# A change to a kernel

A Trainium2 kernel in raw Bass. Each change is traced through the code before it is run; then its result is given, and at the end why.

## The inputs

From the reference program:

~~~python
D_MODEL = 1024
BATCH = 1
SEQ = 512
DEPTH = 2
GRID_W = 64
CTX_LEN = 256
HEAD_DIM = 64
ATT_HEADS = (D_MODEL // 2) // HEAD_DIM
ATT_KV_HEADS = ATT_HEADS // 4
ATT_GROUP = ATT_HEADS // ATT_KV_HEADS
ATT_WIDTH = ATT_HEADS * HEAD_DIM
KV_WIDTH = ATT_KV_HEADS * HEAD_DIM
WINDOW = 128
BLOCK = 128
ROPE_BASE = 10000.0
RWKV_HEADS = (D_MODEL // 2) // HEAD_DIM
RWKV_WIDTH = RWKV_HEADS * HEAD_DIM
DECAY_LORA = 64
ICLR_LORA = 64
GATE_LORA = 128
MLP_HIDDEN = 4 * D_MODEL
N_EVEN = (DEPTH + 1) // 2
N_ODD = DEPTH // 2
NORM_EPS = 1e-6
GN_EPS = 64e-5
ATT_SPLITS = (ATT_WIDTH, KV_WIDTH, KV_WIDTH)
RWKV_SPLITS = (RWKV_WIDTH, RWKV_WIDTH, RWKV_WIDTH, DECAY_LORA, DECAY_LORA, ICLR_LORA, ICLR_LORA, GATE_LORA)
ATT_IN_WIDTH = ATT_WIDTH + 2 * KV_WIDTH
RWKV_IN_WIDTH = 3 * RWKV_WIDTH + 2 * DECAY_LORA + 2 * ICLR_LORA + GATE_LORA
AB_IN_WIDTH = ATT_IN_WIDTH + RWKV_IN_WIDTH
MIX_WIDTH = ATT_WIDTH + RWKV_WIDTH
F32 = jnp.float32
_drawn_inputs = setup_inputs
def setup_inputs(seed: int = 0) -> dict:
    key = jax.random.key(seed)
    ks = jax.random.split(key, 26)
    D = D_MODEL
    def nrm(k, shape, s):
        return jax.random.normal(k, shape, F32) * s
    return {
        'x': nrm(ks[0], (BATCH, SEQ, D), 1.0),
        'c': nrm(ks[1], (BATCH, D), 1.0),
        'ctx': nrm(ks[2], (BATCH, CTX_LEN, D), 1.0),
        'c_ctx': nrm(ks[3], (D,), 1.0),
        'mod_w': nrm(ks[4], (DEPTH, D, 6 * D), 0.5 * D ** -0.5),
        'mod_b': nrm(ks[5], (DEPTH, 6 * D), 0.02),
        'norm_g': 1.0 + nrm(ks[6], (DEPTH, 4, D), 0.02),
        'mlp_w1': nrm(ks[7], (DEPTH, D, MLP_HIDDEN), D ** -0.5),
        'mlp_w2': nrm(ks[8], (DEPTH, MLP_HIDDEN, D), MLP_HIDDEN ** -0.5),
        'ab_w_in': nrm(ks[9], (N_EVEN, D, AB_IN_WIDTH), D ** -0.5),
        'ab_w_out': nrm(ks[10], (N_EVEN, MIX_WIDTH, D), MIX_WIDTH ** -0.5),
        'att_sink': nrm(ks[11], (N_EVEN, ATT_HEADS), 0.5),
        'rwkv_mu': jax.random.uniform(ks[12], (N_EVEN, RWKV_IN_WIDTH), F32, 0.0, 1.0),
        'rwkv_w0': nrm(ks[13], (N_EVEN, 2, RWKV_WIDTH), 0.5),
        'rwkv_w2': nrm(ks[14], (N_EVEN, 2, DECAY_LORA, RWKV_WIDTH), 0.5 * DECAY_LORA ** -0.5),
        'rwkv_a0': nrm(ks[15], (N_EVEN, 2, RWKV_WIDTH), 0.5),
        'rwkv_a2': nrm(ks[16], (N_EVEN, 2, ICLR_LORA, RWKV_WIDTH), 0.5 * ICLR_LORA ** -0.5),
        'rwkv_g2': nrm(ks[17], (N_EVEN, GATE_LORA, RWKV_WIDTH), GATE_LORA ** -0.5),
        'rwkv_kk': 0.85 + nrm(ks[18], (N_EVEN, RWKV_WIDTH), 0.05),
        'rwkv_ka': 1.0 + nrm(ks[19], (N_EVEN, RWKV_WIDTH), 0.05),
        'rwkv_rk': nrm(ks[20], (N_EVEN, RWKV_HEADS, HEAD_DIM), 0.1),
        'rwkv_ln_w': 1.0 + nrm(ks[21], (N_EVEN, RWKV_WIDTH), 0.02),
        'rwkv_ln_b': nrm(ks[22], (N_EVEN, RWKV_WIDTH), 0.02),
        'conv_w_in': nrm(ks[23], (N_ODD, D, 3 * D), D ** -0.5),
        'conv_w': nrm(ks[24], (N_ODD, 3, D), 3.0 ** -0.5),
        'conv_w_out': nrm(ks[25], (N_ODD, D, D), D ** -0.5),
    }
def setup_inputs(seed=0):
    import zlib
    import numpy as np
    out = dict(_drawn_inputs(seed))
    spreads = {}
    factors = {'norm_g': 2.715,
     'att_sink': 64.0,
     'rwkv_w2': 2.894,
     'rwkv_kk': 61.21,
     'rwkv_ka': 2.758,
     'rwkv_ln_w': 38.814,
     'rwkv_ln_b': 34.924}
    for name, (base, spread) in spreads.items():
        noise = np.random.default_rng([zlib.crc32(name.encode()), seed]).standard_normal(out[name].shape)
        drawn = base * np.exp(spread * noise) if base else spread * noise
        out[name] = __import__('jax').numpy.asarray(drawn.astype(out[name].dtype))
    for name, factor in factors.items():
        out[name] = (out[name] * factor).astype(out[name].dtype)
    return out
~~~

## The kernel

This version passes the check below. Parts that the changes do not touch are left out, as marked.

~~~python
# ... lines 1 to 8 stand in the diff
    for name, n in table:
        out[name] = (at, n)
        at += n
    return out, at
def _constants(np, T, C, table):
# ... lines 14 to 24 left out
    out["cos"], out["sin"] = np.cos(ang), np.sin(ang)
    out["band_lo"] = np.where(c >= r, 0.0, -1e30)
# ... lines 27 to 35 stand in the diff
    from contextlib import ExitStack
    import concourse.bass as bass
# ... lines 38 to 40 left out
    MUL, ADD, SUB, MAX, MIN = ALU.mult, ALU.add, ALU.subtract, ALU.max, ALU.min
    P = 128
    T = A["x"].shape[2]
    C = A["ctx"].shape[2]
    KT = A["x"].shape[1]
    N = C + T
    D = KT * P
    EPS, GN_EPS = 1e-6, 64e-5
    DECAY = 0.6065306597126334
    HD = 64
    PAIRS = 4
    Q = 64
    G = 2 * N // P
    GD = N // P
# ... lines 55 to 67 left out
    def sb(stack, name, shape, dt=F32):
        return stack.enter_context(nc.sbuf_tensor(own(name), shape, dt))
# ... lines 70 to 96 left out
    def bank(i, lo=0, hi=512):
        return psum[i // 2][:, (i % 2) * 512 + lo:(i % 2) * 512 + hi]
    def K(name, lo=0, hi=None):
        a, n = cst_at[name]
        return cst[:, a + lo:a + (n if hi is None else hi)]
# ... lines 102 to 104 left out
    def R(name, lo=0, hi=None):
# ... lines 106 to 118 left out
        for _ in range(n):
            nc.tensor.matmul(out[:, 0:width], K("ones"), cst[:, 0:width], start=True, stop=True)
    TG = T // P
    def token_sums(pe, src, out, start, stop, groups=TG):
        for g in range(groups):
            last = nc.tensor.matmul(out[:, g:g + 1], src[:, g * P:(g + 1) * P], K("ones", 0, 1), start=start, stop=stop)
# ... lines 125 to 127 left out
            last = nc.tensor.matmul(out[:, g * P:(g + 1) * P], cols[:, g:g + 1].to_broadcast([P, P]), K("ident"),
                                    start=True, stop=True)
# ... lines 130 to 174 left out
    vT = mixed_in[:, 0:PAIRS * N].rearrange("p (a n) -> p a n", n=N)
    lora = mixed_in[:, PAIRS * N:(PAIRS + 2) * N].rearrange("p (a n) -> p a n", n=N)
    gT = mixed_in[:, (PAIRS + 2) * N:]
    lw = sb(mix, "lw", [P, PAIRS, 2, P])
# ... lines 179 to 185 left out
    both = ((lambda s, m: 2 * (2 * s + m), (C, N)), (lambda s, m: 2 * (2 * s + m) + 1, (0, C)))
# ... lines 187 to 198 left out
        S = sems(until_rwkv, "const_in", "x_in", "cst_in", "csig", "cs_ready", "eps_ready", "early_used", "rows_ready", "folded",
                 "mod_ready", "sq_ready", "sq_used", "acc_ready", "ssum_done", "total_ready", "root_ready", "inv_ready",
                 "rst_done", "hf_ready", "hs_ready", "hhi_ready", "h_even", "h_odd", "dve_chain")
# ... lines 202 to 356 left out
    xs = x[:].rearrange("p k t -> p (k t)")
    key_rot, key_swap, rope0, rope1 = xs[:, 0:N], xs[:, N:2 * N], xs[:, 3 * N:3 * N + T], xs[:, 3 * N + T:3 * N + 2 * T]
    vtok = xs[:, 2 * N:3 * N].rearrange("p (g c) -> p g c", c=P)
    neg_sink = small[:, 32:40]
# ... lines 361 to 367 stand in the diff
    NP = len(PIECES)
    LORA_BANK = (1, 2, 3, 4, 5, 6, 7, 1)
    sigma = [raw[kind][:].rearrange("p k m -> p (k m)")[:, 0:2 * N].rearrange("p (d n) -> p d n", d=2) for kind in range(2)]
# ... lines 371 to 385 stand in the diff
        return ((ap[:, 0:N], 0, N),) if d == 0 else ((ap[:, 0:C][:, ::-1], 0, C), (ap[:, C:N][:, ::-1], C, N))
    Q_AT, K_AT, SUM_AT, INV_AT = S_IN + 2, S_IN + 5, S_IN + 7, (S_IN + 8, S_IN + 9)
    with ExitStack() as st:
# ... lines 389 to 392 left out
        S = sems(until_rwkv, "csa_in", "later_in", "swap_in", "mus_ready", "pad_ready", "pad_used", "mixed", "rot_done", "roped",
                 "vt_done", "tanh_ready", "ksq_ready", "ksum_done", "kroot_ready", "kinv_ready", "kspread", "knormed", "dve_chain")
# ... lines 395 to 405 left out
        with nc.Block() as block:
# ... lines 407 to 422 left out
            def _(pe):
# ... lines 424 to 437 left out
                def lora_pieces():
                    pe.wait_ge(later_in, 16 * PAIRS)
                    pe.wait_ge(tile_free[(S_MOD - 2) % 2][1], nth(S_MOD - 2))
                    pe.wait_ge(tanh_ready, 1)
                    for i, (kind, seg, d) in enumerate(PIECES):
                        if i == 3:
                            pe.wait_ge(knormed, PAIRS)
                        if i == 4:
                            pe.wait_ge(mixed, 14)
                        if i == NP - 1:
                            pe.wait_ge(sig_ready, 1)
                        lo, hi = SEG[seg]
                        r = slice(d * HD, (d + 1) * HD)
                        nc.tensor.matmul(bank(LORA_BANK[i], 0, hi - lo), lw[r, 0, kind, :], lora[r, kind, lo:hi],
                                         start=True, stop=True).then_inc(lora_done, 1)
# ... lines 453 to 506 left out
            def _(act):
# ... lines 508 to 518 left out
                for n in range(S_IN, S_MOD):
# ... lines 520 to 522 left out
                    for m in range(2):
# ... lines 524 to 536 left out
                        else:
# ... lines 538 to 546 left out
                            for lo, hi in segs:
                                i = nc.scalar.activation(d[:, lo - first:hi - first], acc(n, m, lo, hi), ACT.Copy,
                                                         scale=mus[:, 0, j:j + 1])
# ... lines 550 to 561 left out
            def _(dve):
# ... lines 563 to 574 left out
                for j in range(15):
# ... lines 576 to 591 left out
                    if m or j == 14:
# ... lines 593 to 609 left out
                        if n == S_MOD - 2:
                            dve.wait_ge(sig_ready, 4)
                            for d in range(2):
                                nc.vector.tensor_tensor_scan(sigma[0][:, d], K("scan", 0, N), sigma[0][:, d], 0.0, MUL, ADD)\
# ... lines 614 to 617 left out
    AT_, BT, KTL = (sb(rw_sb, n, [P, 2, N]) for n in ("at", "bt", "kt"))
# ... lines 619 to 623 left out
    PC = sb(rw_sb, "PC", [P, 3, 2 * NCH])
# ... lines 625 to 631 stand in the diff
    msum = att_buf[:, NCSA:NCSA + TURNS * 256].rearrange("p (t m) -> p t m", m=256)
    with ExitStack() as st:
# ... lines 634 to 639 left out
        S = sems(until_rwkv, "s_done", "banded", "max_ready", "exp_ready", "pt_done", "pt_ready", "o_done", "o_ready", "ot_done",
                 "dve_chain")
# ... lines 642 to 644 left out
        def keys(b):
            return [j for j in (b - 1, b, b + 1) if 0 <= j < NQ]
# ... lines 647 to 652 left out
        with nc.Block() as block:
# ... lines 654 to 693 left out
            def _(act):
# ... lines 695 to 714 left out
                def exponentials(u):
                    i, b, h = units[u]
                    e = u % 4
                    act.wait_ge(max_ready, u + 1)
                    if u >= 2:
                        act.wait_ge(pt_done, u - 1)
                    if u >= 4:
                        act.wait_ge(o_ready, u - 3)
                    nc.scalar.activation(pr[u % 2][:, 0:width(u)], psum[u % 2][:, 0:width(u)], ACT.Exp,
                                         bias=nmx[:, e:e + 1], scale=HD ** -0.5,
                                         accum_out=rs[:, e:e + 1]).then_inc(exp_ready, 1)
                    nc.scalar.activation(es[:, e:e + 1], R("sink", 2 * i + h, 2 * i + h + 1), ACT.Exp,
                                         bias=nmx[:, e:e + 1], scale=1.0).then_inc(exp_ready, 1)
# ... lines 728 to 745 left out
            def _(pe):
                def scores(u):
# ... lines 748 to 754 left out
                    at = C + js[0] * P
# ... lines 756 to 790 left out
                        nc.tensor.transpose(transposed_at(u, 4), pr[u % 2][:, 4 * P:5 * P], K("ident"))\
# ... lines 792 to 798 left out
                        last = nc.tensor.transpose(bank(i, b * P, (b + 1) * P), oS[:, i, b, :], K("ident"))
                    last.then_inc(ot_done, 1)
            @block.vector
            def _(dve):
# ... lines 803 to 839 left out
                output(NU - 1)
# ... lines 841 to 851 stand in the diff
             ("LT", 1), ("MV", 0), ("RB", 0), ("MV", 1), ("RK", 0), ("b", 1), ("RB", 1), ("k", 0), ("RK", 1), ("k", 1))
    BY_ACT = ("a", "b", "k", "v", "MV")
    NACT = sum(kind in BY_ACT for kind, _ in ORDER)
# ... lines 855 to 866 stand in the diff
        m = ap.rearrange("p (m j) -> p m j", j=Q)
        return (m if d == 0 else m[:, ::-1, :]).rearrange("p (g c) j -> p c g j", c=2)
    with nc.Block() as block:
# ... lines 870 to 877 left out
        def _(pool):
            def modulation(n, t):
# ... lines 880 to 882 left out
                nc.gpsimd.tensor_tensor(r[:], r[:], cs[:, :, 0].unsqueeze(2).to_broadcast([P, KT, 256]), MUL)\
                    .then_inc(mprod_ready, 1)
                for i, w in enumerate((4, 2)):
                    pool.wait_ge(mprod_ready, 3 * b + i + 1)
                    nc.gpsimd.tensor_tensor(r[:, 0:w, :], r[:, 0:w, :], r[:, w:2 * w, :], ADD).then_inc(mprod_ready, 1)
                pool.wait_ge(mprod_ready, 3 * b + 3)
                nc.gpsimd.tensor_tensor(msum[:, t, :], r[:, 0, :], r[:, 1, :], ADD).then_inc(mod_used[n % 2], 1)
            def key_products(p):
                pool.wait_ge(sig_ready, NP * p + NP)
# ... lines 892 to 901 left out
            for p in range(PAIRS):
# ... lines 903 to 907 left out
                for t in range(TURNS):
# ... lines 909 to 922 stand in the diff
                                               src[:, g * P:(g + 1) * P], K("ident"))
                return last
            def products(i, d, kind):
# ... lines 926 to 941 stand in the diff
                                o, a, b = ring(i, h, at, at + Q)[half(c)], BT[r, d, t], RT[r, d, tr]
# ... lines 943 to 948 stand in the diff
                    for h in range(2):
                        for c in range(2):
                            for d in range(2):
                                at = (2 * (g - 3 * gg) + h) * Q
# ... lines 953 to 955 left out
            def chunk_matrices(p):
# ... lines 957 to 959 left out
                for i, (kind, d) in enumerate(ORDER):
                    if i >= 4:
                        pe.wait_ge(*evacuated(p, i - 4))
                    elif p:
                        pe.wait_ge(*((y0_ready, p), (am_ready, 2 * p), (g_ready, 2 * p - 1), (g_ready, 2 * p))[i])
                    else:
                        pe.wait_ge(sig_ready, NP)
# ... lines 967 to 970 left out
                    elif kind in ("a", "b", "k"):
                        last = token_major(i, {"a": AT_, "b": BT, "k": KTL}[kind][:, d, :])
                    elif kind == "MV":
                        if d == 0:
# ... lines 975 to 980 stand in the diff
                        last = products(i, d, kind)
# ... lines 982 to 1022 stand in the diff
                for d in range(2):
                    for h in range(2):
                        r = half(h)
                        z = GP[r, d, 0:Q] if s == 1 else Z[r, d, s - 2, :]
                        at = (2 * (s % 2) + d) * Q
# ... lines 1028 to 1040 left out
            def modulation(p):
                pe.wait_ge(bonus_ready, p + 1)
# ... lines 1043 to 1048 left out
            def bonus(p):
                pe.wait_ge(bs_ready, p + 1)
                if p < PAIRS - 1:
                    pe.wait_ge(sig_ready, NP * (p + 2))
                nc.tensor.matmul(bank(7), K("onesh"), bs[:], start=True, stop=True).then_inc(bonus_done, 1)
            def inverse(p):
# ... lines 1055 to 1087 stand in the diff
                            for c in range(2):
# ... lines 1089 to 1095 stand in the diff
                modulation(p)
                pe.wait_ge(ef_ready, 3 * p + 3)
                for d in range(2):
# ... lines 1099 to 1104 left out
                    last.then_inc(am_done, 1)
# ... lines 1106 to 1108 left out
                for g in range(GL):
                    for d in range(2):
                        for c in range(2):
                            for h in range(2):
                                at = (4 * d + g) * Q
                                last = nc.tensor.matmul(bank(6 + c, at, at + Q)[half(h)], EF[half(c), d, g + GC, h, 0, :],
                                                        RBT[half(c), d, g, h, :], start=True, stop=True)
                last.then_inc(rp_done, 1)
                for g in range(GL):
                    for d in range(2):
                        for c in range(2):
                            for h in range(2):
                                at = (4 * d + g) * Q
# ... lines 1122 to 1160 left out
        def _(act):
            def gate(p, i):
                kind, seg, d = PIECES[i]
                lo, hi = SEG[seg]
                act.wait_ge(lora_done, NP * p + i + 1)
# ... lines 1166 to 1172 stand in the diff
                nc.scalar.activation(Pp[:, d, :, 1:Q + 1], AT_[:, d, :].rearrange("p (n j) -> p n j", j=Q), ACT.Exp,
                                     scale=-DECAY).then_inc(decay_ready, 1)
                nc.scalar.activation(Pn[:, d, :], AT_[:, d, :], ACT.Exp, scale=DECAY).then_inc(decay_ready, 1)
            def keys(p):
                act.wait_ge(sig_ready, NP * p + NP)
                nc.scalar.activation(KTL[:], BT[:], ACT.Identity, scale=R("ka", p, p + 1), bias=oka[:, p:p + 1])\
                    .then_inc(kp_ready, 1)
            def reversed_values(p):
                act.wait_ge(prod_ready, 2 * p + 2)
                nc.scalar.activation(Pn[:, 0, 0:C], vT[:, p, 0:C][:, ::-1], ACT.Copy)
                nc.scalar.activation(Pn[:, 0, C:N], vT[:, p, C:N][:, ::-1], ACT.Copy).then_inc(vr_ready, 1)
            def chunk_matrices(p):
                for i, (kind, d) in enumerate(ORDER):
                    if kind not in BY_ACT:
                        continue
                    act.wait_ge(b_item, len(ORDER) * p + i + 1)
                    src = both_banks(PAIR_OF[i % 4])
# ... lines 1190 to 1192 left out
                    elif kind == "MV":
                        j = nc.scalar.activation(AM[:, :, 3 * d:3 * d + 3, :, 1, :].rearrange("p d g h j -> p d (g h) j"),
                                                 src.rearrange("p b (w j) -> p b w j", j=Q), ACT.Copy)
                    else:
# ... lines 1197 to 1227 stand in the diff
                    for d in range(2):
                        i = nc.scalar.activation(EF[:, d, 2 * k:2 * k + 2].rearrange("p g h w j -> p (g h w j)"),
                                                 bank(3 * d + k), ACT.Copy)
                    i.then_inc(ef_ready, 1)
                act.wait_ge(y0_done, p + 1)
                own = psum[2][:, :].rearrange("p (c d g j) -> p d c g j", c=2, d=2, j=Q)
                nc.scalar.activation(natural_chunks(rT[:, p, :], 0), own[:, 0], ACT.Copy).then_inc(y0a_ready, 1)
# ... lines 1235 to 1241 left out
        def _(dve):
            link = Chain(dve, rw_chain)
            def wide(name, dims, lo=0, hi=None):
                m = K(name, lo, hi).unsqueeze(1).unsqueeze(1)
                return m.to_broadcast([P, *dims, Q])
            def cumulate(p, d):
                dve.wait_ge(sig_ready, NP * p + 4)
                nc.vector.tensor_tensor_scan(AT_[:, d, :], K("scan"), AT_[:, d, :], 0.0, MUL, ADD).then_inc(cum_ready, 1)
# ... lines 1250 to 1253 left out
            def scaled_keys(p):
# ... lines 1255 to 1258 left out
                nc.vector.tensor_tensor(BT[:], BT[:], Pn[:], MUL).then_inc(prod_ready, 1)
# ... lines 1260 to 1276 left out
            def chunk_matrices(p):
                for i, (kind, d) in enumerate(ORDER):
                    if kind in BY_ACT:
                        continue
                    dve.wait_ge(b_item, len(ORDER) * p + i + 1)
# ... lines 1282 to 1292 stand in the diff
                    else:
                        src = both_banks(k, GL * Q).rearrange("p b (g j) -> p b g j", j=Q)
                        o = (RBT if kind == "RB" else RKT)[:, d].rearrange("p g h j -> p h g j")
                        j = nc.vector.tensor_tensor(o[:, :, :, ::-1] if d else o, src, wide("upper_eq", (2, GL)), MUL)
# ... lines 1297 to 1315 stand in the diff
                    at = (2 * (s % 2) + d) * Q
                    nc.vector.scalar_tensor_tensor(Z[:, d, s - 1, :], bank(6, at, at + Q),
# ... lines 1318 to 1322 left out
                nc.vector.tensor_tensor(rT[:, p, :], bank(6), rT[:, p, :], ADD).then_inc(y_ready, 1)
            def inverse(p):
# ... lines 1325 to 1342 stand in the diff
                nc.vector.tensor_tensor(mod[:, at:at + 2 * TURNS], bank(7, 0, 2 * TURNS), prm[:, at:at + 2 * TURNS], ADD)\
                    .then_inc(mod_added, 1)
# ... lines 1345 to 1348 left out
            def results(p):
# ... lines 1350 to 1354 left out
                for d in range(2):
                    dve.wait_ge(am_done, 2 * p + d + 1)
                    nc.vector.tensor_tensor(Am[:, d, :].rearrange("p (g c j) -> p c g j", c=2, j=Q),
                                            both_banks(d).rearrange("p b (g j) -> p b g j", j=Q), wide("eye64", (2, GD)),
                                            ADD).then_inc(am_ready, 1)
                dve.wait_ge(rp_done, p + 1)
# ... lines 1361 to 1398 left out
    with ExitStack() as st:
# ... lines 1400 to 1402 left out
        S = sems(top, "mean_done", "yc_ready", "gsq_ready", "gsum_done", "root_ready", "ginv_ready", "gate_done", "gated",
                 "spread_done", "yn_ready", "o_ready", "hi_made", "lo_made")
# ... lines 1405 to 1408 left out
        with nc.Block() as block:
# ... lines 1410 to 1415 left out
            def _(pe):
                for i in range(PAIRS):
                    nc.tensor.matmul(bank(i), K("onesh"), rT[:, i, :], start=True, stop=True).then_inc(mean_done, 1)
# ... lines 1419 to 1422 left out
                for i in range(PAIRS):
                    pe.wait_ge(gsq_ready, i + 1)
                    for g in range(TG):
                        at = 2 * (i * TG + g)
                        last = nc.tensor.matmul(gsum[:, at:at + 2], sq[i][:, g * P:(g + 1) * P], K("onesh")[:, ::HD],
                                                start=True, stop=True)
# ... lines 1429 to 1637 left out
                                nc.tensor.matmul(bank(5, t, t + 1), late[:, t * P:(t + 1) * P], K("ones", 0, 1),
                                                 start=True, stop=True)
# ... lines 1640 to 1649 left out
                            nc.tensor.matmul(bank(4), K("ones"), sq[k % 2][:], start=k == 0, stop=k == KT - 1)\
# ... lines 1651 to 1780 left out
                            nc.tensor.matmul(bank(5, t, t + 1), late[:, t * P:(t + 1) * P], K("ones", 0, 1), start=True,
                                             stop=True)
# ... lines 1783 to 1856 left out
        S = sems(top, "c_ready", "chi_ready", "clo_ready", "conv_chain")
# ... lines 1858 to 1899 left out
def kernel(**inputs):
# ... lines 1901 to 1905 left out
    T, C, D = v["x"].shape[1], v["ctx"].shape[1], v["x"].shape[2]
# ... lines 1907 to 1937 left out
    at, n = _columns(_PRM)
    prm = np.concatenate([parts[name].reshape(128, -1) for name, _ in _PRM], axis=1)
    assert prm.shape == (128, n)
    lw = np.stack([v["rwkv_w2"][0], v["rwkv_a2"][0]], 0).reshape(2, 128, 4, 128).transpose(2, 1, 0, 3)
# ... lines 1942 to 1956 left out
~~~

## The check

Each version is built for the chip and then run in the instruction-level simulator with its race detector on. The run must end, and the outputs must be finite and agree with the reference within bounds. A version can fail by a data race, a semaphore race, a deadlock, NaN or inf, wrong values, a read of memory that it has not written, or a refusal by the build. The simulator fills memory that was never written with NaN and refuses most reads of bytes that still belong to an earlier tile.

## Change 1, to the kernel above

~~~diff
--- before.py
+++ after.py
@@ -1,8 +1,8 @@
 _PRM = [("modb0", 48), ("modb1", 48), ("g00", 8), ("g01", 8), ("g02", 8), ("g03", 8), ("g10", 8), ("g11", 8),
         ("g12", 8), ("g13", 8), ("mu", 15), ("w0", 8), ("a0", 8), ("kk", 4), ("ka", 4), ("rk", 4), ("lnw", 4),
         ("lnb", 4), ("cw", 24), ("sink", 8), ("c", 16)]
-_CST = [("ident", 128), ("ones", 128), ("onesh", 128), ("scan", 768), ("nupper", 64), ("upper_eq", 64), ("nlvl1", 64),
-        ("eye64", 64), ("lvl", 5 * 64), ("fold", 2)]
+_CST = [("ident", 128), ("ones", 128), ("onesh", 128), ("scan", 768), ("nupper", 64), ("upper_eq", 64), ("nlvl1", 32),
+        ("eye64", 64), ("eye32", 32), ("lvl", 4 * 32), ("fold", 2), ("upper_half", 1)]
 _CSA = [("rot", 128), ("cos", 512), ("sin", 512), ("band_lo", 128), ("band_hi", 128)]
 def _columns(table):
     at, out = 0, {}
@@ -27,9 +27,11 @@
     out["band_hi"] = np.where(c <= r, 0.0, -1e30)
     out["scan"] = np.broadcast_to((np.arange(T + C) % 64 != 0)[None, :], (128, T + C))
     i, j = np.arange(128)[:, None] % 64, np.arange(64)[None, :]
-    l1 = (i // 2 == j // 2) & (i > j)
-    out["nupper"], out["upper_eq"], out["nlvl1"], out["eye64"] = -1.0 * (i < j), i <= j, -1.0 * l1, i == j
-    out["lvl"] = np.concatenate([(i // (2 * n) == j // (2 * n)) & (i // n > j // n) for n in (2, 4, 8, 16, 32)], 1)
+    out["nupper"], out["upper_eq"], out["eye64"] = -1.0 * (i < j), i <= j, i == j
+    a, b = i % 32, np.arange(32)[None, :]
+    out["nlvl1"], out["eye32"] = -1.0 * ((a // 2 == b // 2) & (a > b)), a == b
+    out["lvl"] = np.concatenate([(a // (2 * n) == b // (2 * n)) & (a // n > b // n) for n in (2, 4, 8, 16)], 1)
+    out["upper_half"] = i < 32
     out["fold"] = r % 32 == np.arange(2)[None, :]
     return np.concatenate([np.asarray(out[name]).astype(f) for name, _ in table], axis=1)
 def build(nc, A):
@@ -361,7 +363,8 @@
     NCH = N // Q
     GL = GD - GC
     TURNS = (S_OUT - S_MOD) // PAIRS
-    LVL = 5
+    LVL = 4
+    B = 32
     STEPS = NCH - 2
     PIECES = [(kind, seg, d) for kind in range(2) for seg in range(2) for d in range(2)]
     SEG = ((0, C), (C, N))
@@ -371,15 +374,15 @@
     g2 = lw[:].rearrange("p a k m -> p (a k m)")[:, 0:PAIRS * P]
     names = ("lora_done", "sig_ready", "cum_ready", "decay_ready", "kp_ready", "kpk_ready", "bb_ready", "prod_ready",
              "at_ready", "rt_ready", "vr_ready", "bs_ready", "bonus_done", "bonus_ready", "mod_done", "mod_added",
-             "mprod_ready", "b_item", "b_act", "b_dve", "b_done", "x_ready", "s1_done", "w_ready", "t_done", "xt_ready",
-             "s2_done", "xf_ready", "ef_done", "ef_ready", "rp_done", "rp_ready", "am_done", "am_ready",
+             "mprod_ready", "b_item", "b_act", "b_dve", "b_done", "x_ready", "s1_done", "w_ready", "xt_ready",
+             "s2_done", "corner_eye", "corner_done", "corner_ready", "low_done", "left_ready", "xf_ready", "ef_done", "ef_ready", "rp_done", "rp_ready", "am_done", "am_ready",
              "y0_done", "y0a_ready", "y0_ready", "g_done", "g_ready", "c_done", "z_ready", "y_done", "y_ready",
              "rw_chain", "ones_ready", "ksum_ready")
     g2_in, = sems(until_mlp, "g2_in")
     S = sems(until_mlp, *names, "x_back")
     (lora_done, sig_ready, cum_ready, decay_ready, kp_ready, kpk_ready, bb_ready, prod_ready, at_ready, rt_ready,
      vr_ready, bs_ready, bonus_done, bonus_ready, mod_done, mod_added, mprod_ready, b_item, b_act, b_dve, b_done,
-     x_ready, s1_done, w_ready, t_done, xt_ready, s2_done, xf_ready, ef_done, ef_ready, rp_done, rp_ready,
+     x_ready, s1_done, w_ready, xt_ready, s2_done, corner_eye, corner_done, corner_ready, low_done, left_ready, xf_ready, ef_done, ef_ready, rp_done, rp_ready,
      am_done, am_ready, y0_done, y0a_ready, y0_ready, g_done, g_ready, c_done, z_ready, y_done, y_ready, rw_chain,
      ones_ready, ksum_ready, x_back) = S
     def in_order(d, ap):
@@ -625,7 +628,8 @@
     AM = sb(rw_sb, "AM", [P, 2, GD, 2, 2, Q])
     btt, ktt, vtt = (sb(rw_sb, n, [P, 2, GD, P]) for n in ("b_tok", "k_tok", "v_tok"))
     XM = sb(rw_sb, "XM", [P, 2, 2, GD, 2, Q])
-    XT, MT = XM[:, 0], XM[:, 1]
+    MT = XM[:, 1]
+    XT, corner = (XM[:, i].rearrange("p d g h j -> p d (g h j)").rearrange("p d (m j) -> p d m j", j=Q) for i in range(2))
     RKT = sb(rw_sb, "RKT", [P, 2, GL, 2, Q])
     Rp = att_buf[:, 0:2 * T].rearrange("p (d t) -> p d t", d=2)
     Z = sb(rw_sb, "Z", [P, 2, STEPS, Q])
@@ -841,11 +845,13 @@
                 for i in range(PAIRS):
                     dve.wait_ge(ot_done, i + 1)
                     nc.vector.tensor_copy(attT[:, i, :], bank(i))
-    LT = xs[:, 0:2 * N].rearrange("p (d g q j) -> p d g q j", d=2, g=GD, q=2)
-    X = xs[:, 2 * N:4 * N].rearrange("p (d g q j) -> p d g q j", d=2, g=GD, q=2)
+    LT = xs[:, 0:2 * N].rearrange("p (d m j) -> p d m j", d=2, j=Q)
+    X = xs[:, 2 * N:3 * N].rearrange("p (d m j) -> p d m j", d=2, j=B)
+    XTB = xs[:, 3 * N:4 * N].rearrange("p (d m j) -> p d m j", d=2, j=B)
     EF = xs[:, 0:4 * N].rearrange("p (d g h w j) -> p d g h w j", d=2, g=GD, h=2, w=2)
     RBT = xs[:, 4 * N:4 * N + 2 * T].rearrange("p (d g h j) -> p d g h j", d=2, g=GL, h=2)
-    W1 = MT
+    W1 = corner[:, :, :, 0:B]
+    MS = 2 * GD
     Am, GP = kk2[:, :, 0, :], kk2[:, :, 1, :]
     PAIR_OF = (2, 1, 0, 3)
     ORDER = (("v", 0), ("M", 0), ("v", 1), ("M", 1), ("L", 0), ("a", 0), ("LT", 0), ("a", 1), ("L", 1), ("b", 0),
@@ -855,12 +861,17 @@
     NDVE = len(ORDER) - NACT
     def half(i):
         return slice(i * Q, (i + 1) * Q)
+    def quarter_of(q, b):
+        return slice(q * Q + b * B, q * Q + (b + 1) * B)
     def evacuated(p, i):
         kind = ORDER[i][0] in BY_ACT
         before = sum((k in BY_ACT) == kind for k, _ in ORDER[:i + 1])
         return (b_act, NACT * p + before) if kind else (b_dve, NDVE * p + before)
     def ring(i, b, lo=0, hi=384):
         return bank(2 * PAIR_OF[i % 4] + b, lo, hi)
+    def lora_at(i):
+        lo, hi = SEG[PIECES[i][1]]
+        return bank((4, 5, 7)[i % 3], 0, hi - lo)
     def both_banks(k, n=384):
         return psum[k][:, :].rearrange("p (b w) -> p b w", b=2)[:, :, 0:n]
     def natural_chunks(ap, d):
@@ -909,14 +920,15 @@
                     modulation(S_MOD + TURNS * p + t, t)
         @block.tensor
         def _(pe):
-            def lora_piece(p, i):
-                kind, seg, d = PIECES[i]
+            def lora_pieces(p, j):
+                kind, seg, _ = PIECES[2 * j]
                 lo, hi = SEG[seg]
-                r = slice(d * HD, (d + 1) * HD)
-                if i:
-                    pe.wait_ge(sig_ready, NP * p + i)
-                nc.tensor.matmul(bank(7, 0, hi - lo), lw[r, p, kind, :], lora[r, kind, lo:hi], start=True, stop=True)\
-                    .then_inc(lora_done, 1)
+                if j:
+                    pe.wait_ge(sig_ready, NP * p + 2 * j - 1)
+                for d in range(2):
+                    r = slice(d * HD, (d + 1) * HD)
+                    nc.tensor.matmul(lora_at(2 * j + d), lw[r, p, kind, :], lora[r, kind, lo:hi], start=True, stop=True)\
+                        .then_inc(lora_done, 1)
             def token_major(i, src):
                 for g in range(GD):
                     last = nc.tensor.transpose(ring(i, g // 3, (g % 3) * P, (g % 3 + 1) * P),
@@ -926,16 +938,14 @@
                 for g in range(GC if kind in ("RB", "RK") else 0, GD):
                     for c in range(2):
                         for h in range(2):
-                            e, cx = h ^ c, c ^ d
+                            cx = c ^ d
                             r = half(h)
                             t = slice((2 * g + c) * Q, (2 * g + c + 1) * Q)
                             ta = slice((2 * g + cx) * Q, (2 * g + cx + 1) * Q)
                             tr = slice((2 * (g - GC) + c) * Q, (2 * (g - GC) + c + 1) * Q)
                             at = (g - (GC if kind in ("RB", "RK") else 0)) * Q
                             if kind == "LT":
-                                o, a, b = ring(i, cx, at, at + Q)[half(e)], BT[r, d, t], AT_[r, d, ta]
-                            elif kind == "L":
-                                o, a, b = ring(i, cx, at, at + Q)[half(e)], AT_[r, d, ta], BT[r, d, t]
+                                o, a, b = ring(i, h, at, at + Q)[half(cx)], BT[r, d, t], AT_[r, d, ta]
                             elif kind == "M":
                                 o, a, b = ring(i, h, at, at + Q)[half(c)], KTL[r, d, t], AT_[r, d, ta]
                             elif kind == "RB":
@@ -943,6 +953,17 @@
                             else:
                                 o, a, b = ring(i, h, at, at + Q)[half(c)], KTL[r, d, t], RT[r, d, tr]
                             last = nc.tensor.matmul(o, a, b, start=True, stop=True)
+                return last
+            def diagonal_blocks(i, d):
+                for g in range(GD):
+                    for c in range(2):
+                        for b in range(2):
+                            for h in range(2):
+                                at, cx = g * B, c ^ d
+                                t, ta = (2 * g + c) * Q + b * B, (2 * g + cx) * Q + b * B
+                                last = nc.tensor.matmul(ring(i, h, at, at + B)[quarter_of(cx, b)],
+                                                        AT_[half(h), d, ta:ta + B], BT[half(h), d, t:t + B],
+                                                        start=True, stop=True)
                 return last
             def masked_values(i, gg):
                 for g in range(3 * gg, 3 * gg + 3):
@@ -975,6 +996,8 @@
                             pe.wait_ge(*evacuated(p, ORDER.index(("M", 1))))
                             pe.wait_ge(*evacuated(p, ORDER.index(("v", 1))))
                         last = masked_values(i, d)
+                    elif kind == "L":
+                        last = diagonal_blocks(i, d)
                     else:
                         if kind in ("RB", "RK"):
                             pe.wait_ge(rt_ready, p + 1)
@@ -982,41 +1005,46 @@
                     last.then_inc(b_item, 1)
                 pe.sem_inc(b_done, 1)
             def first_product(p, lv, d):
-                pe.wait_ge(x_ready, 10 * p + 2 * lv + d + 1)
+                n = 2 * (LVL * p + lv) + d
+                pe.wait_ge(x_ready, 2 * p + n + 1)
                 if lv == 0:
                     pe.wait_ge(*evacuated(p, (18, 17)[d]))
-                for g in range(GD):
+                for m in range(MS):
                     for q in range(2):
-                        for e in range(2):
-                            last = nc.tensor.matmul(bank(2 * d + e, g * Q, (g + 1) * Q)[half(q)], LT[half(e), d, g, q, :],
-                                                    X[half(e), d, g, q, :], start=True, stop=True)
+                        for b in range(2):
+                            r = quarter_of(q, b)
+                            last = nc.tensor.matmul(bank(2 * d, m * B, (m + 1) * B)[r], LT[r, d, m, b * B:(b + 1) * B],
+                                                    X[r, d, m, :], start=True, stop=True)
                 last.then_inc(s1_done, 1)
-            def transposes(p, lv, d):
-                n = 10 * p + 2 * lv + d
-                for b in range(2):
-                    if lv or d:
-                        pe.wait_ge(xt_ready, 2 * (n - 1) + b + 1)
-                    else:
-                        pe.wait_ge(*evacuated(p, 16))
-                    for g in range(3 * b, 3 * b + 3):
-                        last = nc.tensor.transpose(bank(4 + b, (g - 3 * b) * P, (g - 3 * b + 1) * P),
-                                                   X[:, d, g].rearrange("p q j -> p (q j)"), K("ident"))
-                    last.then_inc(t_done, 1)
             def second_product(p, lv, d):
-                n = 10 * p + 2 * lv + d
+                n = 2 * (LVL * p + lv) + d
+                pe.wait_ge(xt_ready, 2 * p + n + 1)
                 pe.wait_ge(w_ready, n + 1)
-                pe.wait_ge(xt_ready, 2 * n + 2)
-                for g in range(GD):
-                    for e in range(2):
-                        for q in range(2):
-                            xt, w = XT[half(q), d, g, e, :], W1[half(q), d, g, e, :]
-                            if lv < LVL - 1:
-                                last = nc.tensor.matmul(bank(2 * d + q, g * Q, (g + 1) * Q)[half(e)], xt, w, start=True,
-                                                        stop=True)
-                            else:
-                                last = nc.tensor.matmul(bank(2 * d + e, g * Q, (g + 1) * Q)[half(q)], w, xt, start=True,
-                                                        stop=True)
+                for m in range(MS):
+                    for q in range(2):
+                        for b in range(2):
+                            r = quarter_of(q, b)
+                            last = nc.tensor.matmul(bank(2 * d + 1, m * B, (m + 1) * B)[r], XTB[r, d, m, :],
+                                                    W1[r, d, m, :], start=True, stop=True)
                 last.then_inc(s2_done, 1)
+            def corner_product(p, d):
+                pe.wait_ge(x_ready, 2 * (LVL + 1) * p + 2 * LVL + d + 1)
+                for m in range(MS):
+                    for q in range(2):
+                        r = quarter_of(q, 0)
+                        last = nc.tensor.matmul(bank(2 * d, m * B, (m + 1) * B)[quarter_of(q, 1)], LT[r, d, m, B:Q],
+                                                X[r, d, m, :], start=True, stop=True)
+                last.then_inc(corner_done, 1)
+            def lower_columns(p, d):
+                pe.wait_ge(xt_ready, 2 * (LVL + 1) * p + 2 * LVL + d + 1)
+                pe.wait_ge(corner_eye, p + 1)
+                pe.wait_ge(corner_ready, 2 * p + d + 1)
+                for m in range(MS):
+                    for q in range(2):
+                        r = quarter_of(q, 1)
+                        last = nc.tensor.matmul(bank(2 * d + 1, m * B, (m + 1) * B)[half(q)], corner[r, d, m, :],
+                                                XTB[r, d, m, :], start=True, stop=True)
+                last.then_inc(low_done, 1)
             def state_step(p, s):
                 if s > 1:
                     pe.wait_ge(z_ready, 2 * STEPS * p + 2 * (s - 1))
@@ -1055,33 +1083,28 @@
                 def step(s):
                     if p:
                         state_step(p - 1, s)
-                def piece(i):
-                    if p < PAIRS - 1:
-                        lora_piece(p + 1, i)
                 pe.wait_ge(*evacuated(p, 19))
                 for lv in range(LVL):
                     first_product(p, lv, 0)
                     step(2 * lv + 1)
-                    transposes(p, lv, 0)
-                    if lv < 2:
-                        piece(4 * lv)
-                    if lv == 3:
-                        bonus(p)
                     first_product(p, lv, 1)
-                    if lv < 2:
-                        piece(4 * lv + 1)
-                    transposes(p, lv, 1)
-                    if lv < 2:
-                        piece(4 * lv + 2)
+                    if p < PAIRS - 1:
+                        lora_pieces(p + 1, lv)
                     second_product(p, lv, 0)
                     step(2 * lv + 2)
-                    if lv < 2:
-                        piece(4 * lv + 3)
                     second_product(p, lv, 1)
+                corner_product(p, 0)
+                step(2 * LVL + 1)
+                corner_product(p, 1)
+                bonus(p)
+                lower_columns(p, 0)
+                step(2 * LVL + 2)
+                lower_columns(p, 1)
             def results(p):
                 if p:
                     state_output(p - 1)
                 pe.wait_ge(xf_ready, 2 * p + 2)
+                pe.wait_ge(left_ready, 2 * p + 2)
                 for k in range(3):
                     for g in (2 * k, 2 * k + 1):
                         for h in range(2):
@@ -1089,7 +1112,7 @@
                                 for d in range(2):
                                     at = (2 * (g % 2) + h) * P
                                     last = nc.tensor.matmul(bank(3 * d + k, at, at + P)[half(c)],
-                                                            XT[half(c ^ d), d, g, h ^ c, :],
+                                                            XT[half(c ^ d), d, h * GD + g, :],
                                                             AM[half(c ^ d), d, g, h].rearrange("p w j -> p (w j)"),
                                                             start=True, stop=True)
                     last.then_inc(ef_done, 1)
@@ -1166,7 +1189,7 @@
                 if i == 0:
                     act.wait_ge(b_done, p)
                 o = (BT if kind else AT_)[:, d, lo:hi]
-                nc.scalar.activation(o[:, ::-1] if d else o, bank(7, 0, hi - lo), ACT.Sigmoid,
+                nc.scalar.activation(o[:, ::-1] if d else o, lora_at(i), ACT.Sigmoid,
                                      bias=R("a0" if kind else "w0", 4 * d + p, 4 * d + p + 1)).then_inc(sig_ready, 1)
             def exponentials(p, d):
                 act.wait_ge(cum_ready, 2 * p + d + 1)
@@ -1197,31 +1220,25 @@
                         dst = {"b": btt, "k": ktt, "v": vtt}[kind]
                         j = nc.scalar.activation(dst[:, d].rearrange("p (b g) c -> p b (g c)", b=2), src, ACT.Copy)
                     j.then_inc(b_act, 1)
-            def inverse_rows(p, lv, d):
-                for b in range(2):
-                    n = 2 * (10 * p + 2 * lv + d) + b
-                    act.wait_ge(t_done, n + 1)
-                    nc.scalar.activation(XT[:, d, 3 * b:3 * b + 3].rearrange("p g e j -> p (g e j)"), bank(4 + b, 0, 384),
-                                         ACT.Copy).then_inc(xt_ready, 1)
+            def corner_unit(p):
+                act.wait_ge(b_done, p + 1)
+                nc.scalar.activation(corner[:, :, :, B:Q].rearrange("p d m j -> p (d m) j"),
+                                     K("eye32").unsqueeze(1).to_broadcast([P, 2 * MS, B]), ACT.Copy).then_inc(corner_eye, 1)
+            def left_columns(p, d):
+                act.wait_ge(xt_ready, 2 * (LVL + 1) * p + 2 * LVL + d + 1)
+                nc.scalar.activation(XT[:, d, :, 0:B], XTB[:, d], ACT.Copy, scale=K("upper_half")).then_inc(left_ready, 1)
             def inverse(p):
-                def piece(i):
-                    if p < PAIRS - 1:
+                corner_unit(p)
+                if p < PAIRS - 1:
+                    for i in range(NP):
                         gate(p + 1, i)
-                for lv in range(LVL):
-                    inverse_rows(p, lv, 0)
-                    if lv < 2:
-                        piece(4 * lv)
-                        piece(4 * lv + 1)
-                    if lv == 3 and p < PAIRS - 1:
-                        exponentials(p + 1, 0)
-                    inverse_rows(p, lv, 1)
-                    if lv < 2:
-                        piece(4 * lv + 2)
-                        piece(4 * lv + 3)
-                    if lv == 2 and p < PAIRS - 1:
-                        keys(p + 1)
-                    if lv == 3 and p < PAIRS - 1:
-                        exponentials(p + 1, 1)
+                        if i == NP // 2:
+                            exponentials(p + 1, 0)
+                        if i == NP - 2:
+                            exponentials(p + 1, 1)
+                    keys(p + 1)
+                for d in range(2):
+                    left_columns(p, d)
             def results(p):
                 for k in range(3):
                     act.wait_ge(ef_done, 3 * p + k + 1)
@@ -1282,11 +1299,12 @@
                     k = PAIR_OF[i % 4]
                     src = both_banks(k).rearrange("p b (g j) -> p b g j", j=Q)
                     if kind == "LT":
-                        j = nc.vector.tensor_tensor(LT[:, d].rearrange("p g q j -> p q g j"), src, wide("nupper", (2, GD)),
-                                                    MUL)
+                        j = nc.vector.tensor_tensor(LT[:, d].rearrange("p (h g) j -> p h g j", h=2), src,
+                                                    wide("nupper", (2, GD)), MUL)
                     elif kind == "L":
-                        o = X[:, d].rearrange("p g q j -> p q g j")
-                        j = nc.vector.tensor_tensor(o, src, wide("nlvl1", (2, GD)), MUL)
+                        j = nc.vector.tensor_tensor(X[:, d].rearrange("p (h g) j -> p h (g j)", h=2).rearrange(
+                            "p h (g j) -> p h g j", j=B), both_banks(k, GD * B).rearrange("p b (g j) -> p b g j", j=B),
+                            K("nlvl1").unsqueeze(1).unsqueeze(1).to_broadcast([P, 2, GD, B]), MUL)
                     elif kind == "M":
                         j = nc.vector.tensor_tensor(MT[:, d].rearrange("p g h j -> p h g j"), src, wide("nupper", (2, GD)),
                                                     MUL)
@@ -1297,19 +1315,29 @@
                     j.then_inc(b_dve, 1)
                     if kind == "L":
                         dve.wait_ge(*evacuated(p, i))
-                        o = X[:, d].rearrange("p g q j -> p (g q) j")
-                        nc.vector.tensor_tensor(o, o, K("eye64").unsqueeze(1).to_broadcast([P, 2 * GD, Q]), ADD)\
+                        nc.vector.tensor_tensor(X[:, d], X[:, d], K("eye32").unsqueeze(1).to_broadcast([P, MS, B]), ADD)\
                             .then_inc(x_ready, 1)
+            def blocks_turned(p, lv, d):
+                dve.wait_ge(x_ready, 2 * (LVL + 1) * p + 2 * lv + d + 1)
+                nc.vector.transpose(XTB[:, d].rearrange("p m j -> p (m j)"), X[:, d].rearrange("p m j -> p (m j)"))\
+                    .then_inc(xt_ready, 1)
             def level_mask(p, lv, d):
-                dve.wait_ge(s1_done, 10 * p + 2 * lv + d + 1)
-                nc.vector.tensor_tensor(W1[:, d].rearrange("p g e j -> p e g j"),
-                                        both_banks(d).rearrange("p b (g j) -> p b g j", j=Q),
-                                        wide("lvl", (2, GD), lv * Q, (lv + 1) * Q), MUL).then_inc(w_ready, 1)
+                dve.wait_ge(s1_done, 2 * (LVL * p + lv) + d + 1)
+                nc.vector.tensor_tensor(W1[:, d], bank(2 * d, 0, MS * B).rearrange("p (m j) -> p m j", j=B),
+                                        K("lvl", lv * B, (lv + 1) * B).unsqueeze(1).to_broadcast([P, MS, B]), MUL)\
+                    .then_inc(w_ready, 1)
             def level_add(p, lv, d):
-                dve.wait_ge(s2_done, 10 * p + 2 * lv + d + 1)
-                o = (X if lv < LVL - 1 else XT)[:, d].rearrange("p g q j -> p q g j")
-                nc.vector.tensor_tensor(o, o, both_banks(d).rearrange("p b (g j) -> p b g j", j=Q), ADD)\
-                    .then_inc(x_ready if lv < LVL - 1 else xf_ready, 1)
+                dve.wait_ge(s2_done, 2 * (LVL * p + lv) + d + 1)
+                nc.vector.tensor_tensor(X[:, d], X[:, d], bank(2 * d + 1, 0, MS * B).rearrange("p (m j) -> p m j", j=B), ADD)\
+                    .then_inc(x_ready, 1)
+            def corner_out(p, d):
+                dve.wait_ge(corner_done, 2 * p + d + 1)
+                nc.vector.tensor_copy(W1[:, d], bank(2 * d, 0, MS * B).rearrange("p (m j) -> p m j", j=B))\
+                    .then_inc(corner_ready, 1)
+            def lower_out(p, d):
+                dve.wait_ge(low_done, 2 * p + d + 1)
+                nc.vector.tensor_copy(XT[:, d, :, B:Q], bank(2 * d + 1, 0, MS * B).rearrange("p (m j) -> p m j", j=B))\
+                    .then_inc(xf_ready, 1)
             def state_step(p, s):
                 dve.wait_ge(c_done, STEPS * p + s)
                 for d in range(2):
@@ -1325,18 +1353,27 @@
                 def step(s):
                     if p:
                         state_step(p - 1, s)
+                for d in range(2):
+                    blocks_turned(p, 0, d)
                 for lv in range(LVL):
                     level_mask(p, lv, 0)
                     step(2 * lv + 1)
                     level_mask(p, lv, 1)
                     if p < PAIRS - 1 and lv in (1, 2):
                         cumulate(p + 1, lv - 1)
-                    if lv == 3:
-                        dve.wait_ge(bonus_done, p + 1)
-                        nc.vector.tensor_tensor(vT[:, p, C:N], bank(7), vT[:, p, C:N], MUL).then_inc(bonus_ready, 1)
                     level_add(p, lv, 0)
+                    blocks_turned(p, lv + 1, 0)
                     step(2 * lv + 2)
                     level_add(p, lv, 1)
+                    blocks_turned(p, lv + 1, 1)
+                corner_out(p, 0)
+                step(2 * LVL + 1)
+                corner_out(p, 1)
+                dve.wait_ge(bonus_done, p + 1)
+                nc.vector.tensor_tensor(vT[:, p, C:N], bank(7), vT[:, p, C:N], MUL).then_inc(bonus_ready, 1)
+                lower_out(p, 0)
+                step(2 * LVL + 2)
+                lower_out(p, 1)
             def modulation(p):
                 dve.wait_ge(mod_done, p + 1)
                 at = 16 + 2 * TURNS * p
~~~

### Trace

1. The hunks in order:
   - Constants: `nlvl1` 64→32, `eye32`, `lvl` 4*32, `upper_half`.
   - `LVL = 4`, `B = 32`. `t_done` goes; `corner_eye/done/ready`, `low_done`, `left_ready` come.
   - `XT` and `corner` become flat views of `XM`. `LT` is xs 0:2N, `X` 2N:3N, `XTB` 3N:4N, `W1` the left half of `corner`.
   - `quarter_of`, `lora_at` (banks 4, 5, 7), `lora_pieces`.
   - `diagonal_blocks`. First and second products are 32×32, in banks 2d and 2d+1.
   - `corner_product`, `lower_columns`, new PE `inverse`, new index and wait in `results`.
   - ACT: `corner_unit`, `left_columns`, reordered gates and exponentials. DVE: `blocks_turned`, masks, adds, `corner_out`, `lower_out`.

2. Constants and views. `a` is [128,1] and `b` is [1,32], so `nlvl1` and `eye32` are 32 wide, `lvl` is 128, and `upper_half` is [128,1]. All match the table. GD=6 and MS=12. `LT` is 2*12*64=1536=2N; `X` and `XTB` are 2*12*32=768=N each. `corner` merges d (stride 768) with m (stride 64), regular because 12*64=768. The names tuple and the unpacking list the five new semaphores in the same order.

3. Algebra. `LT` block (g,c,h) has rows at half cx and m=h*6+g (bank h is the h axis of the mask write). `diagonal_blocks` puts L_bb at `quarter_of(cx, b)`, bank h, column g*32; the mask reads 192 columns of both banks, all written. The first product has lhsT = the diagonal block of `LT`, giving -L_bb X_bb. The second has lhsT = `XTB` = X^T, giving X·W. Levels n=2,4,8,16 complete each 32-block inverse. The old n=32 level becomes the corner: `LT[r, d, m, B:Q]` on rows 0-31 gives -L10 X00 at the lower quarter. `lower_columns` has lhsT = [corner | eye] (32×64) and rhs X11^T, so the output is [C^T ; X11^T], the right half of X^T. `left_columns` gives X00^T above and zero below. `XT` is then whole. `results` uses half(c^d) and h*GD+g, the same block that `h ^ c` named before. Values hold.

4. Does the Vector transpose deliver what `XTB` needs? The Trainium skill's VectorE page says it transposes 32×32 blocks independently. The operand is [128,384], four by twelve blocks, each exactly X_bb at its own place. That is the wanted result, SBUF to SBUF.

5. Row tiles into one bank. The first product uses row tiles 0,32,64,96 with bank 2d, but each writes its own quadrant. The corner writes quadrants 32 and 96 from row tiles 0 and 64. `lower_columns` writes 0-63 from row 32 and 64-127 from row 96. `diagonal_blocks` splits its row tiles by bank h. The PSUM page measures a collision for different row tiles in one bank × quadrant; no quadrant gets two row tiles inside these loops. Every group is a single `start=True` matmul, so cleared bits harm no sum.

6. Counts. `x_ready` rises 2 + 8 = 10 a pair. The first product waits 2p+n+1: p=0, lv=0, d=0 gives 1; p=1, lv=2, d=1 gives 2+13+1=16, and 10+4+1+1=16; the last corner wait, p=3, d=1, is 30+8+2=40. `xt_ready` has two at level 0 plus eight, also 10, incremented in order (0,0),(0,1),(1,0)... `s1_done`, `w_ready` and `s2_done` are 8 a pair, matching 2*(LVL*p+lv)+d+1. The corner and low semaphores are 2 a pair, `corner_eye` 1, `left_ready` 2. Each has one incrementing engine.

7. Removed `transposes` carried `evacuated(p, 16)`, guarding banks 4 and 5. Who guards lora pieces 0 and 1 there? Item 16 is ("RB",1), a DVE item; first product lv 0, d=0 waits for item 18, a later DVE item, and `lora_pieces(p+1, 0)` follows it. Closed. Bank 7 (pieces 2 and 5) and bank 6 are covered by item 19 at the start. Banks 0-3 have items 18 and 17.

8. Lora reuse. Piece 2j reuses the bank of 2j-3, piece 2j+1 that of 2j-2; the wait 2j-1 covers pieces 0..2j-2. For j=1: pieces 2 (bank 7) and 3 (bank 4, old piece 0), wait 1. For j=3: pieces 6 (bank 4, old 3) and 7 (bank 5, old 4), wait 5. `bonus` waits for all eight gates before bank 7, which also clears banks 4 and 5 for `results`.

9. Deadlock? DVE at level 1 runs `cumulate(p+1,0)`, needing four gates; PE issues pieces 2,3 at level 1 after only one gate and after first product d=1. ACT after gate 4 waits for the first cumulate, done at DVE level 1; piece 4 comes at PE level 2. After gate 6 it waits for the second cumulate, at DVE level 2, preceded there by first products that PE issues before `lora_pieces`, as it does the state step between them. Piece 6 needs five gates, reached before that wait. Gate 7 then frees `bonus`, and DVE has already signalled `corner_out(1)`. State steps run 1..8 then 9,10 on both engines, equal to STEPS=10. No cycle.

10. Buffer reuse. `corner` aliases `MT`: MV matmuls read it at items 11 and 13. ACT writes the eye after its own `b_item` waits through item 19; DVE writes `W1` after `s1_done`. Next pair's M write on DVE follows `low_done`, whose matmul waited for `corner_eye`. `XTB` rewrite at level lv+1 follows `s2_done` for lv. `corner_out` reads all quadrants of bank 2d; the upper ones hold level-3 first-product data, written, and only `quarter_of(q, 1)` is used. `EF` overwrites `X` and `XTB` after `ef_done`; PE waited for `xf_ready` and `left_ready`, so ACT's read of `XTB` and DVE's transposes are over. `XT` rewrite in the next pair follows ACT's `ef_done` waits, and for DVE PE's later completions.

11. Same-engine hazards on DVE. `level_add` writes `X`, then `blocks_turned` waits for that `x_ready` before reading; the next `level_add` comes after that wait too. The L add waits on `evacuated(p, i)`.

12. Earlier `exponentials(p+1, 0)` writes `Pp` and `Pn`. PE's readers of `Pn` ended by item 2. DVE users of the pair precede `cum_ready` in its stream. Some producers there are left out; the old order also overwrote them before steps 9 and 10, so printed lines show no new reader. `keys` only moves later.

13. Weighing: the riskiest new access is lora's write to banks 4 and 5, closed by the item-18 wait, and next the `corner`/`MT` alias, closed by `b_item` and `low_done`. No fault was found; residual doubt rests on left-out users of `Pp` and on builder rules for the 32-row tiles. The forecast is a pass.

Verdict before the run: it passes the check (chance of passing: 84 in 100).

### Result

The version passed the check. It also gave the right result on a Trainium2 chip.

## Why change 1 passed

A near version failed with a data race:

~~~text
PsumBankConflict: PSUM bank conflict (core 0): PE WRITE(bank3) and the earlier DVE READ(bank3) both use PSUM bank 6, partitions 0-31, and nothing orders them: the earlier instruction is DVE instruction #403 and engine PE is only synchronized with DVE instructions through #398.
[cut]
~~~

From that version to this one:

~~~diff
--- before.py
+++ after.py
@@ -871,5 +871,6 @@
         return bank(2 * PAIR_OF[i % 4] + b, lo, hi)
     def lora_at(i):
-        return (bank(4, 0, C), bank(6, 256, 256 + C), bank(7), bank(5))[i % 4]
+        lo, hi = SEG[PIECES[i][1]]
+        return bank((4, 5, 7)[i % 3], 0, hi - lo)
     def both_banks(k, n=384):
         return psum[k][:, :].rearrange("p (b w) -> p b w", b=2)[:, :, 0:n]
@@ -923,6 +924,6 @@
                 kind, seg, _ = PIECES[2 * j]
                 lo, hi = SEG[seg]
-                if j >= 2:
-                    pe.wait_ge(sig_ready, NP * p + 2 * (j - 1))
+                if j:
+                    pe.wait_ge(sig_ready, NP * p + 2 * j - 1)
                 for d in range(2):
                     r = slice(d * HD, (d + 1) * HD)
~~~

The easiest place to break is where the look-ahead sigmoid inputs land, since they run beside the state steps of the previous pair. `state_step` matmuls write bank 6 at `(2 * (s % 2) + d) * Q`, and DVE reads it with `bank(6, at, at + Q)`. PE issues `lora_pieces(p + 1, lv)` after `step(2 * lv + 1)`, and the PE wait on `z_ready` for that step comes only with the next one. `bank((4, 5, 7)[i % 3], 0, hi - lo)` keeps the pieces out of bank 6.

The near version put every `i % 4 == 1` piece in `bank(6, 256, 256 + C)`. Those columns are disjoint from the state columns, but the bank and quadrants are the same. The message names a PE write and an earlier DVE read of bank 6, partitions 0-31, with DVE instruction #403 read while PE is ordered only through #398. The DVE read is likely the `Z` update; the message does not print the operands.

The rule is from the message and the PSUM skill page: two engines must be ordered per bank and 32-partition quadrant, whatever the columns. Dropping bank 6 leaves three banks, so the wait becomes `NP * p + 2 * j - 1`: pieces 2 and 3 wait for gate 0, which frees bank 4 for piece 3. Banks 4 and 5 are first freed by the item 18 wait in `first_product`.

The trace in hindsight. The forecast was right. Steps 7 and 8 decided it: item 16's banks 4 and 5 are released through the later DVE item 18, and the gate waits 1, 3 and 5 cover each reuse in the ring of three. Step 3 has a slip: with C the corner product -L10 X00, `lower_columns` gives [C^T X11^T ; X11^T], not [C^T ; X11^T]; that is the right half of X^T, so its conclusion holds. Step 7 covers bank 6 only for its first use, and no step says that the state steps share that bank with a DVE reader, the hazard the near version met. Step 12 rested on left-out users of `Pn` and `Pp`. The pass settles its doubts about those and about the builder's acceptance of the 32-row tiles; the chip run gave the right result too.

To carry over. When look-ahead matmuls get new PSUM homes, list every bank that another engine still reads between the PE waits, and compare by bank and quadrant, not by columns; then recount the reuse wait for the new ring length.
